# A change to a kernel

A Trainium2 kernel in raw Bass. Each change is traced through the code before it is run; then its result is given, and at the end why.

## The inputs

From the reference program:

~~~python
D_MODEL = 1024
BATCH = 1
SEQ = 256
DEPTH = 2
N_A_LAYERS = DEPTH // 2
N_B_LAYERS = DEPTH - N_A_LAYERS
HEAD_DIM = 64
A_HEADS = D_MODEL // (2 * HEAD_DIM)
A_VDIM = 2 * HEAD_DIM
A_QK_WIDTH = A_HEADS * 2 * HEAD_DIM
A_V_WIDTH = A_HEADS * A_VDIM
B_HEADS = D_MODEL // HEAD_DIM
B_WIDTH = B_HEADS * HEAD_DIM
FFN_HIDDEN = 256 * ((8 * D_MODEL // 3 + 255) // 256)
BLOCK_Q = 128
NUM_BUCKETS = 32
MAX_DISTANCE = 128
N_MOD = 9
EPS = 1e-6
DEPTH_2 = 1
N_MEM = 256
SC_WIDTH = D_MODEL
SC_KERNEL = 3
CF_WIDTH = D_MODEL
CF_KERNEL = 31
XA_HEADS = 4
XA_HEAD_DIM = D_MODEL // XA_HEADS
PEER_HEADS = 8
PEER_NKEYS = 128
PEER_TOPK = 16
PEER_QDIM = 256
PEER_HALF = PEER_QDIM // 2
PEER_EXPERTS = PEER_NKEYS * PEER_NKEYS
PEER_CHUNK = 128
IN_COLS = 3 * SC_WIDTH + 2 * CF_WIDTH + 2 * D_MODEL
_drawn_inputs = setup_inputs
def setup_inputs(seed=0):
    out = dict(first_inputs(seed))
    for name, value in second_inputs(seed + 1).items():
        if name != "x":
            out[name + "_2"] = value
    return out
def setup_inputs(seed=0):
    import zlib
    import numpy as np
    out = dict(_drawn_inputs(seed))
    spreads = {}
    factors = {'norm_g': 3.036,
     'a_lambda': 4.542,
     'a_subln_g': 3.97,
     'kv_ada_b': 3.365,
     'kv_norm_g': 4.913,
     'cf_b_pw1_2': 4.069,
     'cf_conv_b_2': 2.688,
     'cf_ln_g_2': 3.91,
     'cf_ln_b_2': 4.441,
     'cf_b_pw2_2': 3.095,
     'norm_xa_g_2': 8.0,
     'norm_mem_g_2': 7.204,
     'final_norm_g_2': 8.036,
     'norm_peer_g_2': 8.0,
     'peer_u_2': 2.673}
    for name, (base, spread) in spreads.items():
        noise = np.random.default_rng([zlib.crc32(name.encode()), seed]).standard_normal(out[name].shape)
        drawn = base * np.exp(spread * noise) if base else spread * noise
        out[name] = __import__('jax').numpy.asarray(drawn.astype(out[name].dtype))
    for name, factor in factors.items():
        out[name] = (out[name] * factor).astype(out[name].dtype)
    return out
~~~

## The kernel

This version passes the check below. Parts that the changes do not touch are left out, as marked.

~~~python
import math
from contextlib import ExitStack
import numpy as np
import concourse.bass as bass
from concourse import mybir
F32 = mybir.dt.float32
F32R = mybir.dt.float32r
U32 = mybir.dt.uint32
ACT = mybir.ActivationFunctionType
ALU = mybir.AluOpType
AX = mybir.AxisListType
P = 128
D = 1024
DC = D // P
SEQ = 256
TT = SEQ // P
FFN = 256 * ((8 * D // 3 + 255) // 256)
FC = FFN // P
HD = 64
A_HEADS = D // (2 * HD)
B_HEADS = D // HD
NB = 32
# ... lines 23 to 27 left out
PH, NK, TK = 8, 128, 16
SLOTS_PER_TILE = PH * TK
# ... lines 30 to 42 left out
NORMS = [(G, MOD_L0), (G + 8, MOD_L0 + 24), (G + 16, MOD_L0 + 48), (COL["kv_norm_g"], MOD_KV),
         (G + 24, MOD_L1), (G + 32, MOD_L1 + 24), (G + 40, MOD_L1 + 48),
         (COL["final_g"], None), (COL["norm_mix_g"], None), (COL["norm_mem_g"], None),
# ... lines 46 to 52 stand in the diff
WO_TILE = WO_K * P
# ... lines 54 to 76 left out
LIN = {}
# ... lines 78 to 81 left out
LOW = []
def _plan():
    counts, unit, lows = {"a": 0, "d": 0}, 0, {"v": 0, "p": 0}
# ... lines 85 to 111 left out
        ln.unit_end, ln.freed_a, ln.freed_d = unit, counts["a"], counts["d"]
        LIN[name] = ln
# ... lines 114 to 122 left out
EARLY_TAPS = 22
# ... lines 124 to 131 stand in the diff
def eaten(n):
    return n + 1 if n < 2 * DIRECT else n - 1
def at(i, step, base):
    return base if i is None else i * step + base
class Chain:
    def __init__(self, eng, sem):
        self.eng, self.sem, self.n, self.i, self.step = eng, sem, 0, None, 0
    def __call__(self, ins, lag=0):
# ... lines 140 to 143 left out
    def enter(self, i, step):
        self.i, self.step, self.start = i, step, self.n
    def sync(self):
        self.eng.wait_ge(self.sem, at(self.i, self.step, self.n))
    def leave(self, rounds):
        assert self.n - self.start == self.step, (self.n - self.start, self.step)
        self.n = self.start + rounds * self.step
        self.i = None
def build_program(nc, a, out):
    ctx = ExitStack()
    with ctx:
        def sb(name, shape, dt=F32):
            return ctx.enter_context(nc.sbuf_tensor(name, shape, dt))
        def sem(name):
            return ctx.enter_context(nc.semaphore(name))
        arena_at = (nc.sbuf_base + 31) // 32 * 32
        KF = 1024
        RAW_AT, WH_AT, WL_AT = 0, 6 * KF, 12 * KF
        MOD_AT, HH_AT, HL_AT, SQ_AT, KS_AT, VS_AT, X_AT = (18 * KF, 22 * KF, 24 * KF, 26 * KF, 28 * KF, 30 * KF, 32 * KF)
        WORK_AT = 34 * KF
        ARENA = 48 * KF
        sb("arena", [P, ARENA])
        def place(name, at_, n, dt=F32, parts=P):
            assert at_ + n <= ARENA
            return nc.alloc_sbuf_tensor_at(name, [parts, n], dt, offset=arena_at + 4 * at_)
        def three(t, k):
            return t[:, :].rearrange("p (a b) -> p a b", a=k)
# ... lines 171 to 189 stand in the diff
        X = three(place("X", X_AT, DC * SEQ), DC)
        work = place("work", WORK_AT, 14 * KF)
        first = place("first", WORK_AT + 6 * KF, 4 * TILE)
        first_more = place("first_more", HH_AT, 2 * TILE)
        GUH = three(place("GUH", WORK_AT, FC * SEQ, F32R), FC)
        GUL = three(place("GUL", WORK_AT + FC * SEQ, FC * SEQ, F32R), FC)
# ... lines 196 to 203 left out
        ident = sb("ident", [P, P])
        ones = sb("ones", [P, P])
        mask = sb("mask", [P, SEQ])
        iota16 = sb("iota16", [P, TK])
        table = sb("table", [NB + 1, A_HEADS])
        table_rep = work[0:NB + 1, 4096:5120].rearrange("p (h n) -> p h n", h=A_HEADS)
        onehot = work[0:NB + 1, 5120:5632]
# ... lines 211 to 218 left out
        f_sum = sb("f_sum", [B_HEADS, SEQ])
        f_neg = sb("f_neg", [B_HEADS, SEQ])
        subk = mod_acc[:, 0, 0:2 * NK].rearrange("p (a n) -> p a n", a=2)
# ... lines 222 to 230 stand in the diff
            v = work[:, lo:lo + n]
            if len(shape) == 2:
                return v.rearrange("p (a b) -> p a b", a=shape[0])
            if len(shape) == 3:
                return v.rearrange("p (a b c) -> p a b c", a=shape[0], b=shape[1])
            return v
        silu = wk(2 * FC * SEQ, 512, 2, SEQ)
        graw = wk(2 * FC * SEQ + 512, 512, 2, SEQ)
        stg = wk(0, 4096, A_HEADS, 512)
        T = wk(12288, 2048, DC, SEQ)
        QT = wk(0, 2048, DC, SEQ)
# ... lines 242 to 244 left out
        LG = wk(8192, 1024, 2, 2, SEQ)
        EX = (wk(9216, 1024, 2, 2, SEQ), wk(12288, 1024, 2, 2, SEQ))
        PR = wk(10240, 1024, 2, 2, SEQ)
        PT = (wk(11264, 1024, 2, 512), wk(13312, 1024, 2, 512))
        DQ = wk(2048, 2048, DC, SEQ)
        DK = wk(4096, 2048, DC, SEQ)
# ... lines 251 to 256 left out
        Z = wk(6400, 2048, DC, SEQ)
        SG = wk(8448, 2048, DC, SEQ)
        CG = wk(10496, 2048, DC, SEQ)
        T0 = wk(12544, 512, 2, SEQ)
        T1 = wk(13056, 512, 2, SEQ)
# ... lines 262 to 268 stand in the diff
        def mr(n, a0=None, dt=None):
# ... lines 270 to 274 left out
        gfin = mr(D)
        TV = mr(256, 2 * PH)
        TI = mr(256, 2 * PH, U32)
        TIF = mr(256, 2 * PH)
        FV = mr(128, PH)
        FP = mr(128, PH, U32)
        AI = mr(128, None, U32)
        BI = mr(128, None, U32)
        AF = mr(128)
        BF = mr(128)
        I0 = mr(128)
        I1 = mr(128)
        IDX = mr(256, 2, U32)
        GT = mr(256, 2)
        DOT = mr(256, 2)
        CF = mr(256, 2)
        GS = mr(16)
        YS = mr(4)
        assert at_mr[0] <= 2 * TILE
        ps = ctx.enter_context(nc.psum_tensor("ps", [P, 8, 512], F32))
        ps_norm = ps[:, 4, 0:SEQ]
        ps_mod = ps[:, 7, 0:8]
# ... lines 297 to 307 stand in the diff
        def first_tile(n):
            if n < 4:
                return first[:, n * TILE:(n + 1) * TILE]
# ... lines 311 to 322 left out
        low = {"v": sem("low_by_vector"), "p": sem("low_by_pool")}
# ... lines 324 to 330 left out
        out_written = sem("out_written")
# ... lines 332 to 334 left out
        dve_step = sem("dve_step")
# ... lines 336 to 356 left out
        units_done = sem("units_done")
        freed = {"a": sem("freed_by_scalar"), "d": sem("freed_by_vector")}
# ... lines 359 to 383 left out
        tok_turned = sem("tok_turned")
        tok_ready = sem("tok_ready")
        sub_scores = sem("sub_scores")
        s_ready = sem("s_ready")
        gate_diff = sem("gate_diff")
        gate_exp = sem("gate_exp")
# ... lines 390 to 399 stand in the diff
        block = ctx.enter_context(nc.Block())
        @block.sync
        def _(sp):
            sp.dma_start(table[0:NB, :], a["rel_bias"]).then_inc(small_loaded, 16)
            sp.dma_start(onehot[:, :], a["onehot"]).then_inc(small_loaded, 16)
            sp.dma_start(lamp[:, :], a["a_lambda"].partition_broadcast(P).rearrange("q a n -> q (a n)")).then_inc(small_loaded, 16)
            sp.dma_start(fgate_b[:, :], a["fgate_b"]).then_inc(small_loaded, 16)
# ... lines 407 to 442 left out
            sp.wait_ge(el_ready, ESET["c3"] + DC)
            sp.dma_start(MEM, a["memT"]).then_inc(mem_loaded, 16)
            for name in ("cf_out", "mix_out"):
                tiles(name)
            for name in ("x_k", "x_v", "x_q", "x_o", "pq"):
                tiles(name)
# ... lines 449 to 455 stand in the diff
            step = Chain(pool, pool_step)
            step(nc.gpsimd.memset(ident[:, :], 0.0))
            nc.gpsimd.affine_select(out=ident[:, :], in_=ident[:, :], compare_op=ALU.not_equal, fill=1.0, base=0,
# ... lines 459 to 536 left out
            lows("attX", OT)
# ... lines 538 to 566 stand in the diff
            def freed_wait(q, i):
                if i is None:
                    e, n = FREE[q - BANKS]
                    pe.wait_ge(freed[e], n)
                    return
                e, n = FREE[q - BANKS + 2 * BODY]
                pe.wait_ge(freed[e], i * BODY + (n - BODY))
            def product(out_, whole, split, k0, k1, first, last, left=False):
                for k in range(k0, k1):
                    for n, (u, v_) in enumerate(((0, 0), (0, 1), (1, 0))):
                        ops = (whole(u, k), split(v_, k))
                        ins = mm(out_, ops[1] if left else ops[0], ops[0] if left else ops[1],
                                 start=(first and k == k0 and n == 0), stop=(last and k == k1 - 1 and n == 2))
                return ins
# ... lines 581 to 585 left out
            def feat_tile(name, t, i=None, mid=None, new=None):
# ... lines 587 to 591 left out
                src = (EH, EL) if second else (HH, HL)
                if new is not None and t == 0:
                    hi_sem, lo_sem, n0 = (eh_ready, el_ready, ESET[new]) if second else (hh_ready, hl_ready, SET[new])
                    for part in range(2):
                        for m in range(2):
                            q = ln.chunk0 + m
                            if part == 0:
                                freed_wait(q, i)
                            for k in range(DC):
# ... lines 601 to 607 stand in the diff
                    return
                for m in range(2):
                    q = ln.chunk0 + 2 * t + m
# ... lines 611 to 617 stand in the diff
                    last.then_inc(units_done, 1)
            def tok_tile(name, t, mid=None):
# ... lines 620 to 623 left out
                for m in range(TT):
                    q = ln.chunk0 + TT * t + m
# ... lines 626 to 632 stand in the diff
                pe.wait_ge(acc_ready, at(i, 2, summed(q)))
                if q >= 1:
                    pe.wait_ge(mods_ready, at(i, 2, summed(q) - 1))
                for m in range(4):
                    last = mm(ps_mod[:, m:m + 1], mod_acc[:, q % 2, m * P:(m + 1) * P], ones[:, 0:1],
# ... lines 638 to 649 left out
            def ffn(f, w_in, w_out, new, nxt, ada):
# ... lines 651 to 661 left out
                lo = LIN[w_out]
                for t in range(16):
                    g = lo.tile0 + t
                    tile_wait(g)
                    m, half = t // 2, t % 2
                    q = lo.chunk0 + m
                    if half == 0:
                        freed_wait(q, None)
# ... lines 670 to 676 stand in the diff
                        mod_sum(ada // 2 + 7 + (m - 3) // 2)
# ... lines 678 to 755 left out
            pe.wait_ge(table_ready, 1)
# ... lines 757 to 763 stand in the diff
            pe.wait_ge(mod_loaded[1], 16)
            for m in range(4):
                for k in range(DC):
                    w = mod_ring[:, (k // 4) * TILE:(k // 4 + 1) * TILE].rearrange("p (k n) -> p k n", k=4)
                    last = mm(ps_direct[:, m:m + 1], w[:, k % 4, m * P:(m + 1) * P], c_act[:, k:k + 1],
# ... lines 769 to 839 left out
            pe.wait_ge(freed["a"], LIN["x_q"].freed_a)
            pe.wait_ge(freed["d"], LIN["x_v"].freed_d)
            attention("X")
            pe.wait_ge(attn_ready, STEP_END["X"])
            residual("x_o", "attX", N_PEER)
# ... lines 845 to 856 stand in the diff
                feat_tile("pq", t, new="n11", mid=(lambda: head_scores(t - 1)) if t else None)
            head_scores(7)
            for b in range(8):
                src, t, half = (T, X)[b // 4], (b // 2) % 2, b % 2
                if b >= 2:
                    pe.wait_ge(tok_ready, b - 1)
# ... lines 863 to 868 stand in the diff
            f = nc.scalar.activation
            def split(g, i=None):
                if g >= N_TILES:
                    return
                act.wait_ge(w_loaded[g % RING], at(i, 16 * BODY // RING, 16 * (g // RING + 1)))
# ... lines 874 to 906 left out
            def norm_high(n, second=False):
                for k in range(DC):
                    act.wait_ge(t_ready, 8 * n + k + 1)
                    if second:
                        f(EH[:, k, :], T[:, k, :], ACT.Copy).then_inc(eh_ready, 1)
                    else:
                        f(HH[:, k, :], T[:, k, :], ACT.Copy).then_inc(hh_ready, 1)
            def take(name, q, dst, func=ACT.Copy, **kw):
# ... lines 915 to 921 stand in the diff
                def slot_(t, i=None):
# ... lines 923 to 925 left out
# ... lines 926 to 932 stand in the diff
                    split(ln.tile0 + t + 3, i)
                split(ln.tile0 + 2)
                with act.Fori(0, 3) as i:
# ... lines 936 to 940 left out
                lo = LIN[w_out]
# ... lines 942 to 1004 left out
            f(c_act[:, :], col("c", 0, DC), ACT.Silu).then_inc(c_ready, 1)
            act.wait_ge(lam_sum_ready, 1)
# ... lines 1007 to 1013 stand in the diff
            norm_root(0)
            act.wait_ge(freed["a"], 6)
            act.wait_ge(freed["d"], 2)
            act.dma_start(bias_rows.rearrange("h (p j) -> p h j", p=P), stg).then_inc(rows_written, 16)
# ... lines 1018 to 1165 left out
            norm_high(N_PEER)
# ... lines 1167 to 1173 stand in the diff
                for q in (2 * t, 2 * t + 1):
                    take("pq", q, QP[:, q, :])
# ... lines 1176 to 1178 left out
            for b in range(8):
                dst = (HTOK, XTOK)[b // 4]
                act.wait_ge(tok_turned, b + 1)
                f(dst[:, (b // 2) % 2, (b % 2) * 512:(b % 2 + 1) * 512], ps[:, b % 2, :], ACT.Copy).then_inc(tok_ready, 1)
            def gates_exp(n):
# ... lines 1184 to 1201 stand in the diff
            v = nc.vector
            def split(g, i=None):
                if g < N_TILES and LOW[g][0] == "v":
                    dve.wait_ge(hi_ready, at(i, BODY, g + 1))
                    v.tensor_tensor(slot(w_lo, g), slot(raw, g), f32(slot(w_hi, g)), ALU.subtract
                                    ).then_inc(low["v"], 1)
# ... lines 1208 to 1245 left out
            def norm(n, src, name=None, mods_done=None, dst=None):
# ... lines 1247 to 1255 left out
                def low(k):
# ... lines 1257 to 1263 left out
                if m0 is not None:
                    for k in range(DC):
                        low(k)
            def take(name, q, op):
# ... lines 1268 to 1274 stand in the diff
                def slot_(t, i=None):
# ... lines 1276 to 1282 left out
                    q = ln.chunk0 + 2 * t + 1
# ... lines 1284 to 1290 stand in the diff
                        step.enter(i, 4 * 3)
                    for t in range(BODY):
                        slot_(t, i)
# ... lines 1294 to 1299 left out
                lo = LIN[w_out]
# ... lines 1301 to 1376 left out
            dve.sem_inc(vec_consts, 1)
# ... lines 1378 to 1381 left out
            step(v.tensor_tensor(lam_prod[:, :, :], lp[:, :, 0, :], lp[:, :, 1, :], ALU.mult))
# ... lines 1383 to 1389 stand in the diff
            step(v.tensor_tensor(lam_vec[:, 1:2], lam_exp[:, 1:2], lam_exp[:, 0:1], ALU.subtract))
            step(v.tensor_scalar(lam_vec[:, 1:2], lam_vec[:, 1:2], -LAM_INIT, None, ALU.add))
# ... lines 1392 to 1515 left out
            for t in range(4):
                split(LIN["cf_out"].tile0 + t + 2)
# ... lines 1518 to 1524 stand in the diff
            residual("mix_out")
# ... lines 1526 to 1536 left out
                split(LIN["x_q"].tile0 + t + 2)
# ... lines 1538 to 1666 stand in the diff
    exact = NB // 2
# ... lines 1668 to 1690 left out
    pairs = [m + half * FC for m in range(FC) for half in range(2)]
# ... lines 1692 to 1736 left out
~~~

## The check

Each version is built for the chip and then run in the instruction-level simulator with its race detector on. The run must end, and the outputs must be finite and agree with the reference within bounds. A version can fail by a data race, a semaphore race, a deadlock, NaN or inf, wrong values, a read of memory that it has not written, or a refusal by the build. The simulator fills memory that was never written with NaN and refuses most reads of bytes that still belong to an earlier tile.

## Change 1, to the kernel above

~~~diff
--- before.py
+++ after.py
@@ -46,7 +46,8 @@
          (COL["norm_xa_g"], None), (COL["norm_peer_g"], None)]
 N_FINAL, N_MIX, N_MEM, N_XA, N_PEER = 7, 8, 9, 10, 11
 RING = 3
-BANKS = 3
+OUT_BANKS = (0, 1, 2, 3, 5, 6)
+BANKS = len(OUT_BANKS)
 BODY = 6
 TILE = DC * 2 * P
 WO_K = FC // 2
@@ -124,8 +125,22 @@
 GROUP = 16
 HALF = PH // 2
 N_GROUPS = SLOTS_PER_TILE // GROUP
+ROW_SLOTS = 32
+MATRIX_ROWS = sorted([*range(0, 27, 2), 9, 19])
+DIAGS = len(MATRIX_ROWS)
+ROUNDS = SLOTS_PER_TILE // ROW_SLOTS
+def _consumers():
+    out, counts = [], {"d": 0, "t": 0}
+    for n in range(2 * TT * SLOTS_PER_TILE):
+        values = (n // SLOTS_PER_TILE) % 2 == 1
+        e = "t" if values and n % ROW_SLOTS in MATRIX_ROWS else "d"
+        counts[e] += 1
+        out.append((e, counts[e]))
+    return out
+ROW_USE = _consumers()
 PRESUM = {n: k + 1 for k, n in enumerate([1, 2, 3, 5, 6, N_FINAL, N_XA, N_PEER])}
 PRE = 6
+LOWS_IN_ALL = {e: max(n for e_, n in LOW if e_ == e) for e in "vp"}
 LOW_STEP = {e: sum(LOW[g][0] == e for g in range(BODY)) for e in "vp"}
 def summed(q):
     return q + 1 if q < DIRECT else q
@@ -171,19 +186,24 @@
         raw = place("raw", RAW_AT, RING * TILE)
         w_hi = place("w_hi", WH_AT, RING * TILE, F32R)
         w_lo = place("w_lo", WL_AT, RING * TILE, F32R)
-        rows_ring = place("rows_ring", RAW_AT, GROUP * D)
-        YO = three(place("YO", RAW_AT + GROUP * D, TT * D), TT)
+        rows_ks = place("rows_ks", KS_AT, 2 * D)
+        rows_low = place("rows_low", RAW_AT, 18 * D)
+        rows_hh = place("rows_hh", HH_AT + D, D)
+        rows_high = place("rows_high", WORK_AT + 7 * KF, 7 * D)
+        rows_x = place("rows_x", X_AT, 2 * D)
+        rows_s = place("rows_s", WORK_AT, 2 * D)
+        ROWS = ([(rows_ks, k) for k in range(2)] + [(rows_low, k) for k in range(18)] + [(rows_hh, 0)]
+                + [(rows_high, k) for k in range(7)] + [(rows_x, k) for k in range(2)] + [(rows_s, k) for k in range(2)])
+        diag = three(place("diag", HL_AT, DIAGS * P), DIAGS)
         mod_ring = place("mod_ring", MOD_AT, 2 * TILE)
         HH = three(place("HH", HH_AT, DC * SEQ, F32R), DC)
         HL = three(place("HL", HL_AT, DC * SEQ, F32R), DC)
-        YACC = three(place("YACC", HH_AT, 2 * D), 2)
-        junk = three(place("junk", HL_AT, 2 * D), 2)
+        YODD = place("YODD", HH_AT, D)
         SQ = three(place("SQ", SQ_AT, DC * SEQ), DC)
         XTOK = three(place("XTOK", SQ_AT, TT * D), TT)
         KS = three(place("KS", KS_AT, DC * SEQ), DC)
         bias = KS
         EH = three(place("EH", KS_AT, DC * SEQ, F32R), DC)
-        CA2 = three(place("CA2", KS_AT, PH * TK * TK), PH)
         VS = three(place("VS", VS_AT, TT * D), TT)
         EL = three(place("EL", VS_AT, DC * SEQ, F32R), DC)
         HTOK = three(place("HTOK", VS_AT, TT * D), TT)
@@ -222,9 +242,6 @@
         nmax = sb("nmax", [P, 2, 4])
         rowsum = sb("rowsum", [P, 2, 4])
         rscale = sb("rscale", [P, 2, 4])
-        stage = sb("stage", [P, 2, GROUP], U32)
-        dot16 = sb("dot16", [P, GROUP])
-        coef16 = sb("coef16", [P, GROUP])
         eps = sb("eps", [P, 1])
         act_scratch = sb("act_scratch", [P, 1])
         def wk(lo, n, *shape):
@@ -262,7 +279,8 @@
         ZB = wk(13568, 256)
         S = (wk(0, 2048, 2 * PH, NK), wk(2048, 2048, 2 * PH, NK))
         S2 = wk(4096, 2048, 2 * PH, NK)
-        CA = wk(6144, 2048, PH, TK * TK)
+        CA = wk(6144, 512, 2, TK * TK)
+        CA2 = wk(6656, 512, 2, TK * TK)
         NS = HALF * TK
         QP = wk(8192, 4096, 2 * PH, SEQ)
         at_mr = [0]
@@ -297,11 +315,15 @@
         ps_direct = ps[:, 6, 0:4]
         ps_s = (ps[:, 5:7, :], ps[:, 2:5:2, :])
         PT_BANK = (7, 3)
-        ps_f = ps[0:B_HEADS, 5, 0:SEQ]
+        ps_f = ps[0:B_HEADS, 4, 0:SEQ]
+        SUBKEY_BANK = (4, 7)
         SUB_BANK = (1, 3, 0, 2)
         bias_rows = nc.dram_tensor("bias_rows", (A_HEADS, P * 512), F32).ap()
         def col(name, k=0, n=1):
             return prm[:, COL[name] + k:COL[name] + k + n]
+        def row_slot(n):
+            ring_, k = ROWS[n % ROW_SLOTS]
+            return ring_[:, k * D:(k + 1) * D]
         def slot(ring_, g, width=None):
             lo = (g % RING) * TILE
             return ring_[:, lo:lo + (TILE_WIDTH[g] if width is None else width)]
@@ -390,10 +412,13 @@
         idx_ready = sem("idx_ready")
         dots_ready = sem("dots_ready")
         gelu_ready = sem("gelu_ready")
-        staged = sem("staged")
-        row_loaded = [sem(f"row_loaded{s}") for s in range(GROUP)]
-        rows_free = sem("rows_free")
-        rows_asked = sem("rows_asked")
+        cf_ready = sem("cf_ready")
+        diag_ready = sem("diag_ready")
+        row_loaded = [sem(f"row_loaded{s}") for s in range(ROW_SLOTS)]
+        rows_used = {"d": sem("rows_used_by_vector"), "t": sem("rows_used_by_tensor")}
+        x_summed = sem("x_summed")
+        zeros_ready = sem("zeros_ready")
+        sums_done = sem("sums_done")
         y_ready = sem("y_ready")
         yroot_ready = sem("yroot_ready")
         yo_ready = sem("yo_ready")
@@ -449,7 +474,7 @@
             sp.dma_start(gfin, a["final_norm_g"].partition_broadcast(P).rearrange("q a n -> q (a n)")).then_inc(gfin_loaded, 16)
             for t in range(TT):
                 sp.wait_ge(yo_ready, t + 1)
-                sp.dma_start(out[t], YO[:, t, :]).then_inc(out_written, 16)
+                sp.dma_start(out[t], XTOK[:, t, :]).then_inc(out_written, 16)
             sp.wait_ge(out_written, 16 * TT)
         @block.gpsimd
         def _(pool):
@@ -538,29 +563,31 @@
             presums(N_PEER)
             lows("n11", T)
             splits("pq")
-            pool.wait_ge(units_done, LIN["pq"].unit_end)
-            def gather(t, part, first, pairs):
-                rows = (a["peer_u"], a["peer_v"])[part]
-                seg = 2 * t + part
-                with pool.Fori(0, pairs) as i:
-                    for g in range(2):
-                        group = seg * N_GROUPS + first + g
-                        lo = i * (2 * GROUP) + (first + g) * GROUP
-                        nc.gpsimd.tensor_copy(stage[:, g, :], IDX[:, t, bass.ds(lo, GROUP)]).then_inc(staged, 1)
-                        pool.wait_ge(staged, i * 2 + (group + 1))
-                        for j in range(GROUP):
-                            if j % 4 == 0:
-                                pool.wait_ge(rows_free, i * (2 * GROUP) + (group * GROUP + j + 4))
-                                pool.sem_inc(rows_asked, 1)
-                            pool.indirect_dma_start(
-                                out=rows_ring[:, j * D:(j + 1) * D], out_offset=None, in_=rows,
-                                in_offset=bass.IndirectOffsetOnAxis(ap=stage[:, g, j:j + 1], axis=0),
-                            ).then_inc(row_loaded[j], 16)
-            for t in range(TT):
-                for half in range(2):
-                    pool.wait_ge(idx_ready, 2 * t + half + 1)
-                    gather(t, 0, half * N_GROUPS // 2, N_GROUPS // 4)
-                gather(t, 1, 0, N_GROUPS // 2)
+            for n in range(2 * TT * SLOTS_PER_TILE):
+                seg, slot_ = n // SLOTS_PER_TILE, n % SLOTS_PER_TILE
+                t, rows = seg // 2, (a["peer_u"], a["peer_v"])[seg % 2]
+                if seg % 2 == 0 and slot_ % (HALF * TK) == 0:
+                    pool.wait_ge(idx_ready, 2 * t + slot_ // (HALF * TK) + 1)
+                if n == 2:
+                    for e in "vp":
+                        pool.wait_ge(low[e], LOWS_IN_ALL[e])
+                if n == 8:
+                    pool.wait_ge(units_done, LIN["pq"].unit_end)
+                if n == 22:
+                    pool.wait_ge(sub_scores, TT * PH)
+                if n == 26:
+                    pool.wait_ge(tok_turned, 4)
+                if n == 28:
+                    pool.wait_ge(tok_turned, 8)
+                if n == 30:
+                    pool.wait_ge(idx_ready, 2)
+                if n >= ROW_SLOTS and n % 2 == 0:
+                    for e, used in dict(ROW_USE[k] for k in (n - ROW_SLOTS, n - ROW_SLOTS + 1)).items():
+                        pool.wait_ge(rows_used[e], used)
+                pool.indirect_dma_start(
+                    out=row_slot(n), out_offset=None, in_=rows,
+                    in_offset=bass.IndirectOffsetOnAxis(ap=IDX[:, t, slot_:slot_ + 1], axis=0),
+                ).then_inc(row_loaded[n % ROW_SLOTS], 16)
         @block.tensor
         def _(pe):
             mm, turn = nc.tensor.matmul, nc.tensor.transpose
@@ -601,7 +628,7 @@
                                 if m == 0:
                                     pe.wait_ge((hi_sem, lo_sem)[part], n0 + k + 1)
                                 for u in range(2 - part):
-                                    last = mm(ps[:, q % BANKS, 0:SEQ], w[u][:, k, m * P:(m + 1) * P], src[part][:, k, :],
+                                    last = mm(ps[:, OUT_BANKS[q % BANKS], 0:SEQ], w[u][:, k, m * P:(m + 1) * P], src[part][:, k, :],
                                               start=(part == 0 and k == 0 and u == 0), stop=(part == 1 and k == DC - 1))
                             if part == 1:
                                 last.then_inc(units_done, 1)
@@ -611,7 +638,7 @@
                     freed_wait(q, i)
                     if m == 1 and mid is not None:
                         mid()
-                    o = ps[:, q % BANKS, 0:SEQ]
+                    o = ps[:, OUT_BANKS[q % BANKS], 0:SEQ]
                     wk_ = lambda u, k: w[u][:, k, m * P:(m + 1) * P]
                     xk_ = lambda u, k: src[u][:, k, :]
                     last = product(o, wk_, xk_, 0, DC, True, True)
@@ -626,7 +653,7 @@
                     freed_wait(q, None)
                     if m == 1 and mid is not None:
                         mid()
-                    product(ps[:, q % BANKS, 0:2 * P], lambda u, k: w[u][:, k, :],
+                    product(ps[:, OUT_BANKS[q % BANKS], 0:2 * P], lambda u, k: w[u][:, k, :],
                             lambda u, k: (HH, HL)[u][:, k, m * P:(m + 1) * P], 0, DC, True, True, left=True
                             ).then_inc(units_done, 1)
             def mod_sum(q, i=None):
@@ -670,7 +697,7 @@
                     if m == 0:
                         pe.wait_ge(hidden_lo, 2 + FC * f + WO_K * (half + 1))
                     w = wparts(g)
-                    product(ps[:, q % BANKS, 0:SEQ], lambda u, k: w[u][:, k - WO_K * half, :],
+                    product(ps[:, OUT_BANKS[q % BANKS], 0:SEQ], lambda u, k: w[u][:, k - WO_K * half, :],
                             lambda u, k: (GUH, GUL)[u][:, k, :], WO_K * half, WO_K * (half + 1), half == 0, half == 1
                             ).then_inc(units_done, 1)
                     if more and half == 0 and m in (3, 5):
@@ -757,7 +784,7 @@
             for h in range(A_HEADS):
                 if h >= BANKS:
                     freed_wait(h, None)
-                mm(ps[:, h % BANKS, :], table_rep[:, h, :], onehot, start=True, stop=True).then_inc(units_done, 1)
+                mm(ps[:, OUT_BANKS[h % BANKS], :], table_rep[:, h, :], onehot, start=True, stop=True).then_inc(units_done, 1)
             norm_sum(0)
             pe.wait_ge(c_ready, 1)
             pe.wait_ge(mod_loaded[0], 16)
@@ -845,12 +872,12 @@
             def head_scores(h):
                 pe.wait_ge(freed["a"], FREE[LIN["pq"].chunk0 + 2 * h + 1][1])
                 for t in range(TT):
-                    if h >= 2:
-                        pe.wait_ge(s_ready, 2 * (h - 2) + t + 1)
+                    if h >= 1:
+                        pe.wait_ge(s_ready, 2 * (h - 1) + t + 1)
                     if h == 0 and t == 0:
                         pe.wait_ge(sub_loaded, 16)
                     for p_ in range(2):
-                        last = mm(ps[:, 3 + 2 * (h % 2) + t, p_ * NK:(p_ + 1) * NK], QP[:, 2 * h + p_, t * P:(t + 1) * P],
+                        last = mm(ps[:, SUBKEY_BANK[t], p_ * NK:(p_ + 1) * NK], QP[:, 2 * h + p_, t * P:(t + 1) * P],
                                   subk[:, p_, :], start=True, stop=True)
                     last.then_inc(sub_scores, 1)
             for t in range(8):
@@ -863,6 +890,24 @@
                 for c in range(4):
                     last = turn(ps[:, b % 2, c * P:(c + 1) * P], src[:, 4 * half + c, t * P:(t + 1) * P], ident[:, :])
                 last.then_inc(tok_turned, 1)
+            pe.wait_ge(tok_ready, 8)
+            pe.wait_ge(s_ready, 2 * PH)
+            for t in range(TT):
+                for c in range(2):
+                    last = mm(ps[:, 2 * t + c, :], ident[:, :], XTOK[:, t, c * 512:(c + 1) * 512], start=True, stop=False)
+                last.then_inc(x_summed, 1)
+                with pe.Fori(0, ROUNDS) as i:
+                    for d, k in enumerate(MATRIX_ROWS):
+                        pe.wait_ge(diag_ready, i * DIAGS + (t * ROUNDS * DIAGS + d + 1))
+                        pe.wait_ge(row_loaded[k], i * 16 + 16 * ((2 * t + 1) * ROUNDS + 1))
+                        for c in range(2):
+                            last = mm(ps[:, 2 * t + c, :], diag[:, d, :], row_slot(k)[:, c * 512:(c + 1) * 512],
+                                      start=False, stop=False)
+                        last.then_inc(rows_used["t"], 1)
+                pe.wait_ge(zeros_ready, 1)
+                for c in range(2):
+                    last = mm(ps[:, 2 * t + c, 0:P], mask[:, 0:P], mask[:, 0:P], start=False, stop=True)
+                last.then_inc(sums_done, 1)
         @block.scalar
         def _(act):
             step = Chain(act, act_step)
@@ -915,7 +960,7 @@
                 q = LIN[name].chunk0 + q
                 act.wait_ge(units_done, CHUNK_UNIT[q])
                 assert FREE[q][0] == "a"
-                f(dst, ps[:, q % BANKS, 0:SEQ], func, **kw).then_inc(freed["a"], 1)
+                f(dst, ps[:, OUT_BANKS[q % BANKS], 0:SEQ], func, **kw).then_inc(freed["a"], 1)
             def ffn(n, w_in, w_out, nxt, ada):
                 ln = LIN[w_in]
                 more = ada is not None
@@ -926,7 +971,7 @@
                     q = ln.chunk0 + 2 * t
                     act.wait_ge(units_done, at(i, 2 * BODY, CHUNK_UNIT[q]))
                     act.wait_ge(freed["d"], at(i, BODY, FREE[q + 1][1] - 2))
-                    f(silu[:, t % 2, :], ps[:, q % BANKS, 0:SEQ], ACT.Silu).then_inc(freed["a"], 1)
+                    f(silu[:, t % 2, :], ps[:, OUT_BANKS[q % BANKS], 0:SEQ], ACT.Silu).then_inc(freed["a"], 1)
                     act.wait_ge(freed["d"], at(i, BODY, FREE[q + 1][1]))
                     dst = GUH[:, t, :] if i is None else GUH[:, bass.ds(i * BODY + t, 1), :].rearrange("p a n -> p (a n)")
                     f(dst, graw[:, t % 2, :], ACT.Copy).then_inc(hidden_hi, 1)
@@ -1007,7 +1052,7 @@
             f(lam_exp[:, :], lam_sum[:, :], ACT.Exp).then_inc(lam_exp_ready, 1)
             for h in (0, 2, 4, 5, 6, 7):
                 act.wait_ge(units_done, h + 1)
-                f(stg[:, h, :], ps[:, h % BANKS, :], ACT.Copy).then_inc(freed["a"], 1)
+                f(stg[:, h, :], ps[:, OUT_BANKS[h % BANKS], :], ACT.Copy).then_inc(freed["a"], 1)
             act.wait_ge(x_loaded, 16)
             for k in range(DC):
                 square(0, k)
@@ -1167,7 +1212,7 @@
             def sub_copies(h):
                 for t in range(TT):
                     act.wait_ge(sub_scores, 2 * h + t + 1)
-                    f(S[t][:, 2 * h:2 * h + 2, :].rearrange("p a n -> p (a n)"), ps[:, 3 + 2 * (h % 2) + t, 0:2 * NK],
+                    f(S[t][:, 2 * h:2 * h + 2, :].rearrange("p a n -> p (a n)"), ps[:, SUBKEY_BANK[t], 0:2 * NK],
                       ACT.Copy).then_inc(s_ready, 1)
             for t in range(8):
                 split(LIN["pq"].tile0 + t + 2)
@@ -1184,18 +1229,28 @@
                 t, cs = n // 2, slice(n % 2 * HALF * TK, (n % 2 + 1) * HALF * TK)
                 act.wait_ge(gate_diff, n + 1)
                 f(GT[:, t, cs], GT[:, t, cs], ACT.Exp).then_inc(gate_exp, 1)
+            def diagonals(t):
+                for k in range(SLOTS_PER_TILE):
+                    if k % ROW_SLOTS not in MATRIX_ROWS:
+                        continue
+                    used = ROW_USE[(2 * t + 1) * SLOTS_PER_TILE + k][1]
+                    if used > DIAGS:
+                        act.wait_ge(rows_used["t"], used - DIAGS)
+                    f(diag[:, (used - 1) % DIAGS, :], ident[:, :], ACT.Copy, scale=CF[:, t, k:k + 1]).then_inc(diag_ready, 1)
             gates_exp(0)
             gates_exp(1)
             for t in range(TT):
-                if t:
-                    gates_exp(3)
                 act.wait_ge(dots_ready, t + 1)
                 f(DOT[:, t, :], DOT[:, t, :], ACT.Gelu).then_inc(gelu_ready, 1)
+                act.wait_ge(cf_ready, t + 1)
+                diagonals(t)
                 if t == 0:
                     gates_exp(2)
                 act.wait_ge(y_ready, t + 1)
-                step(f(YO[:, t, :], YACC[:, 0, :], ACT.Square, accum_out=YS[:, t:t + 1]))
+                step(f(YODD[:, :], XTOK[:, t, :], ACT.Square, accum_out=YS[:, t:t + 1]))
                 f(YS[:, t:t + 1], YS[:, t:t + 1], ACT.Sqrt, scale=1.0 / D, bias=eps[:, :]).then_inc(yroot_ready, 1)
+                if t == 0:
+                    gates_exp(3)
         @block.vector
         def _(dve):
             step = Chain(dve, dve_step)
@@ -1268,7 +1323,7 @@
                 q = LIN[name].chunk0 + q
                 dve.wait_ge(units_done, CHUNK_UNIT[q])
                 assert FREE[q][0] == "d"
-                op(ps[:, q % BANKS, 0:SEQ]).then_inc(freed["d"], 1)
+                op(ps[:, OUT_BANKS[q % BANKS], 0:SEQ]).then_inc(freed["d"], 1)
             def ffn(n, w_in, w_out, gate0, ada):
                 ln = LIN[w_in]
                 more = ada is not None
@@ -1284,7 +1339,7 @@
                     dve.wait_ge(units_done, at(i, 2 * BODY, CHUNK_UNIT[q]))
                     dve.wait_ge(freed["a"], at(i, BODY, FREE[q - 1][1]))
                     dve.wait_ge(hidden_lo, at(i, BODY, FC * n + t + 1))
-                    v.tensor_tensor(graw[:, t % 2, :], ps[:, q % BANKS, 0:SEQ], silu[:, t % 2, :], ALU.mult
+                    v.tensor_tensor(graw[:, t % 2, :], ps[:, OUT_BANKS[q % BANKS], 0:SEQ], silu[:, t % 2, :], ALU.mult
                                     ).then_inc(freed["d"], 1)
                 with dve.Fori(0, 3) as i:
                     if more:
@@ -1383,7 +1438,7 @@
             v.reduce_sum(lam_sum[:, :], lam_prod[:, :, :], axis=AX.X).then_inc(lam_sum_ready, 1)
             for h in (1, 3):
                 dve.wait_ge(units_done, h + 1)
-                v.tensor_copy(stg[:, h, :], ps[:, h % BANKS, :]).then_inc(freed["d"], 1)
+                v.tensor_copy(stg[:, h, :], ps[:, OUT_BANKS[h % BANKS], :]).then_inc(freed["d"], 1)
             dve.wait_ge(prm_loaded, 16)
             dve.wait_ge(c_ready, 1)
             dve.wait_ge(lam_exp_ready, 1)
@@ -1518,7 +1573,7 @@
                 for q in (2 * t, 2 * t + 1):
                     qq = LIN["cf_out"].chunk0 + q
                     dve.wait_ge(units_done, CHUNK_UNIT[qq])
-                    step(v.scalar_tensor_tensor(CG[:, q, :], ps[:, qq % BANKS, 0:SEQ], col("b_pw2", q), CG[:, q, :],
+                    step(v.scalar_tensor_tensor(CG[:, q, :], ps[:, OUT_BANKS[qq % BANKS], 0:SEQ], col("b_pw2", q), CG[:, q, :],
                                                 ALU.add, ALU.mult))
                     v.tensor_tensor(SG[:, q, :], SG[:, q, :], CG[:, q, :], ALU.add).then_inc(freed["d"], 1)
             norm(N_MEM, MEM)
@@ -1538,129 +1593,160 @@
             attention("X")
             residual("x_o")
             norm(N_PEER, X)
+            def post(ins):
+                ins.then_inc(dve_step, 1)
+                step.n += 1
+            def need(lag=0):
+                dve.wait_ge(dve_step, step.n - lag)
             def head_best(t, h):
+                hps = (2 * h, 2 * h + 1)
+                s_, ca, ca2 = S[t], CA[:, h % 2, :], CA2[:, h % 2, :]
                 dve.wait_ge(s_ready, 2 * h + t + 1)
-                hps = (2 * h, 2 * h + 1)
-                s_ = S[t]
                 for hp in hps:
-                    step(v.max(TV[:, hp, 0:8], s_[:, hp, :]), lag=1)
+                    need(1)
+                    post(v.max(TV[:, hp, 0:8], s_[:, hp, :]))
+                yield
                 for hp in hps:
-                    step(v.max_index(TI[:, hp, 0:8], TV[:, hp, 0:8], s_[:, hp, :]), lag=1)
-                    step(v.match_replace(S2[:, hp, :], TV[:, hp, 0:8], s_[:, hp, :], -3.0e38), lag=1)
+                    need(1)
+                    post(v.max_index(TI[:, hp, 0:8], TV[:, hp, 0:8], s_[:, hp, :]))
+                    need(1)
+                    post(v.match_replace(S2[:, hp, :], TV[:, hp, 0:8], s_[:, hp, :], -3.0e38))
+                    yield
                 for hp in hps:
-                    step(v.max(TV[:, hp, 8:16], S2[:, hp, :]), lag=1)
+                    need(1)
+                    post(v.max(TV[:, hp, 8:16], S2[:, hp, :]))
+                yield
                 for hp in hps:
-                    step(v.max_index(TI[:, hp, 8:16], TV[:, hp, 8:16], S2[:, hp, :]), lag=1)
+                    need(1)
+                    post(v.max_index(TI[:, hp, 8:16], TV[:, hp, 8:16], S2[:, hp, :]))
+                yield
                 pair = [P, TK, TK]
-                step(v.tensor_tensor(CA[:, h, :].rearrange("p (a b) -> p a b", a=TK),
+                need(1)
+                post(v.tensor_tensor(ca.rearrange("p (a b) -> p a b", a=TK),
                                      TV[:, 2 * h, :].unsqueeze(2).broadcast_to(pair),
                                      TV[:, 2 * h + 1, :].unsqueeze(1).broadcast_to(pair), ALU.add))
-                step(v.max(FV[:, h, 0:8], CA[:, h, :]))
-                step(v.max_index(FP[:, h, 0:8], FV[:, h, 0:8], CA[:, h, :]), lag=1)
-                step(v.match_replace(CA2[:, h, :], FV[:, h, 0:8], CA[:, h, :], -3.0e38))
-                step(v.max(FV[:, h, 8:16], CA2[:, h, :]))
-                step(v.max_index(FP[:, h, 8:16], FV[:, h, 8:16], CA2[:, h, :]))
+                yield
+                need()
+                post(v.max(FV[:, h, 0:8], ca))
+                yield
+                need()
+                post(v.max_index(FP[:, h, 0:8], FV[:, h, 0:8], ca))
+                post(v.match_replace(ca2, FV[:, h, 0:8], ca, -3.0e38))
+                yield
+                need()
+                post(v.max(FV[:, h, 8:16], ca2))
+                yield
+                need()
+                post(v.max_index(FP[:, h, 8:16], FV[:, h, 8:16], ca2))
+                yield
             def choose(t, half):
                 hs = slice(half * HALF, (half + 1) * HALF)
                 hp2 = slice(2 * half * HALF, 2 * (half + 1) * HALF)
                 n_ = HALF * TK
                 cs = slice(half * n_, (half + 1) * n_)
-                v.tensor_copy(TIF[:, hp2, :], TI[:, hp2, :])
+                fp = FP[:, hs, :].rearrange("p h k -> p (h k)")
+                need()
                 v.tensor_tensor(GT[:, t, cs].rearrange("p (h k) -> p h k", h=HALF), FV[:, hs, :],
                                 FV[:, hs, 0:1].broadcast_to([P, HALF, TK]), ALU.subtract).then_inc(gate_diff, 1)
-                fp = FP[:, hs, :].rearrange("p h k -> p (h k)")
-                v.tensor_scalar(AI[:, cs], fp, 4, None, ALU.logical_shift_right)
-                step(v.tensor_scalar(BI[:, cs], fp, TK - 1, None, ALU.bitwise_and))
-                v.tensor_copy(AF[:, cs], AI[:, cs])
-                step(v.tensor_copy(BF[:, cs], BI[:, cs]))
+                post(v.tensor_copy(TIF[:, hp2, :], TI[:, hp2, :]))
+                post(v.tensor_scalar(AI[:, cs], fp, 4, None, ALU.logical_shift_right))
+                post(v.tensor_scalar(BI[:, cs], fp, TK - 1, None, ALU.bitwise_and))
+                yield
+                need()
+                post(v.tensor_copy(AF[:, cs], AI[:, cs]))
+                post(v.tensor_copy(BF[:, cs], BI[:, cs]))
                 tif = TIF[:, hp2, :].rearrange("p (h s) k -> p h s k", s=2)
-                for src, side, dst, room in ((AF, 0, I0, S[t]), (BF, 1, I1, S2)):
-                    eq = room[:, hp2, :].rearrange("p a n -> p (a n)").rearrange("p (c j) -> p c j", c=n_)
-                    step(v.tensor_tensor(eq, src[:, cs].unsqueeze(2).broadcast_to([P, n_, TK]),
+                eqs = [room[:, hp2, :].rearrange("p a n -> p (a n)").rearrange("p (c j) -> p c j", c=n_) for room in (S[t], S2)]
+                e4s = [eq.rearrange("p (h k) j -> p h k j", h=HALF) for eq in eqs]
+                yield
+                for src, eq in zip((AF, BF), eqs):
+                    need(1)
+                    post(v.tensor_tensor(eq, src[:, cs].unsqueeze(2).broadcast_to([P, n_, TK]),
                                          iota16[:, :].unsqueeze(1).broadcast_to([P, n_, TK]), ALU.is_equal))
-                    e4 = eq.rearrange("p (h k) j -> p h k j", h=HALF)
-                    step(v.tensor_tensor(e4, e4, tif[:, :, side, :].unsqueeze(2).broadcast_to([P, HALF, TK, TK]), ALU.mult))
-                    step(v.reduce_sum(dst[:, cs], eq, axis=AX.X))
+                    yield
+                for side in range(2):
+                    need(1)
+                    post(v.tensor_tensor(e4s[side], e4s[side], tif[:, :, side, :].unsqueeze(2).broadcast_to([P, HALF, TK, TK]),
+                                         ALU.mult))
+                    yield
+                for dst, eq in zip((I0, I1), eqs):
+                    need(1)
+                    post(v.reduce_sum(dst[:, cs], eq, axis=AX.X))
+                    yield
+                need()
                 v.scalar_tensor_tensor(IDX[:, t, cs], I0[:, cs], float(NK), I1[:, cs], ALU.mult, ALU.add
                                        ).then_inc(idx_ready, 1)
+                yield
+            def search(t):
+                for h in range(PH):
+                    yield from head_best(t, h)
+                    if h % HALF == HALF - 1:
+                        yield from choose(t, h // HALF)
             def gates(t):
                 gt = GT[:, t, :].rearrange("p (h k) -> p h k", h=PH)
                 dve.wait_ge(gate_exp, 2 * t + 2)
                 step(v.reduce_sum(GS[:, 8:16], gt, axis=AX.X))
                 step(v.reciprocal(GS[:, 8:16], GS[:, 8:16]))
                 step(v.tensor_tensor(gt, gt, GS[:, 8:16].unsqueeze(2).broadcast_to([P, PH, TK]), ALU.mult))
-            dve.sem_inc(rows_free, GROUP)
-            for h in range(PH):
-                head_best(0, h)
-                if h % HALF == HALF - 1:
-                    choose(0, h // HALF)
+            for _ in search(0):
+                pass
             dve.wait_ge(tok_ready, 8)
             dve.wait_ge(gfin_loaded, 16)
-            def dot(t, group, j, dst, i=None):
-                dve.wait_ge(row_loaded[j], at(i, 16, 16 * (group + 1)))
-                v.scalar_tensor_tensor(junk[:, j % 2, :], rows_ring[:, j * D:(j + 1) * D], 1.0, HTOK[:, t, :],
-                                       ALU.mult, ALU.mult, accum_out=dst).then_inc(rows_free, 1)
-                if j >= 1:
-                    dve.wait_ge(rows_free, at(i, GROUP, GROUP * (group + 1) + j))
-            def weighted(t, first, n):
-                seg = (2 * t + 1) * N_GROUPS + first
-                with dve.Fori(0, n) as i:
-                    step.enter(i, 1)
-                    step(v.tensor_copy(coef16[:, :], CF[:, t, bass.ds(i * GROUP + first * GROUP, GROUP)]))
-                    step.leave(n)
-                    for j in range(GROUP):
-                        dve.wait_ge(row_loaded[j], i * 16 + 16 * (seg + 1))
-                        y = YACC[:, j % 2, :]
-                        v.scalar_tensor_tensor(y, rows_ring[:, j * D:(j + 1) * D], coef16[:, j:j + 1], y,
-                                               ALU.mult, ALU.add).then_inc(rows_free, 1)
-                        if j >= 1:
-                            dve.wait_ge(rows_free, i * GROUP + (GROUP * (seg + 1) + j))
-                    dve.wait_ge(rows_free, i * GROUP + GROUP * (seg + 2))
-            def dots(t, first, n):
-                seg = 2 * t * N_GROUPS + first
-                with dve.Fori(0, n) as i:
-                    for j in range(GROUP):
-                        dot(t, seg, j, dot16[:, j:j + 1], i)
-                    dve.wait_ge(rows_free, i * GROUP + GROUP * (seg + 2))
-                    step.enter(i, 1)
-                    step(v.tensor_copy(DOT[:, t, bass.ds(i * GROUP + first * GROUP, GROUP)], dot16[:, :]))
-                    step.leave(n)
+            def dot(t, k):
+                n = 2 * t * SLOTS_PER_TILE + k
+                dve.wait_ge(row_loaded[n % ROW_SLOTS], 16 * (n // ROW_SLOTS + 1))
+                v.scalar_tensor_tensor(row_slot(n), row_slot(n), 1.0, HTOK[:, t, :], ALU.mult, ALU.mult,
+                                       accum_out=DOT[:, t, k:k + 1]).then_inc(rows_used["d"], 1)
+            def weighted(t, k):
+                n = (2 * t + 1) * SLOTS_PER_TILE + k
+                used = ROW_USE[n][1] - 1
+                i = used - ROW_USE[(2 * t + 1) * SLOTS_PER_TILE - 1][1]
+                y = YODD[:, :] if i % 2 else XTOK[:, t, :]
+                dve.wait_ge(row_loaded[n % ROW_SLOTS], 16 * (n // ROW_SLOTS + 1))
+                if i < 2:
+                    ins = v.tensor_scalar(y, row_slot(n), CF[:, t, k:k + 1], None, ALU.mult)
+                else:
+                    dve.wait_ge(rows_used["d"], used - 1)
+                    ins = v.scalar_tensor_tensor(y, row_slot(n), CF[:, t, k:k + 1], y, ALU.mult, ALU.add)
+                ins.then_inc(rows_used["d"], 1)
+            def finish(t):
+                dve.wait_ge(yroot_ready, t + 1)
+                step(v.reciprocal(YS[:, 2 + t:3 + t], YS[:, t:t + 1]))
+                v.scalar_tensor_tensor(XTOK[:, t, :], XTOK[:, t, :], YS[:, 2 + t:3 + t], gfin,
+                                       ALU.mult, ALU.mult).then_inc(yo_ready, 1)
+            v.memset(mask[:, :], 0.0).then_inc(zeros_ready, 1)
+            later = search(1)
             for t in range(TT):
-                if t == 0:
-                    for g in range(N_GROUPS):
-                        for j in range(GROUP):
-                            n_ = g * GROUP + j
-                            dot(t, g, j, DOT[:, t, n_:n_ + 1])
-                        dve.wait_ge(rows_free, GROUP * (g + 2))
-                        if g >= HALF:
-                            head_best(1, g - HALF)
-                else:
-                    dots(t, 0, 2)
-                    for h in range(HALF + 2, PH):
-                        head_best(1, h)
-                    choose(1, 1)
-                    dots(t, 2, N_GROUPS - 2)
+                for k in range(SLOTS_PER_TILE):
+                    dot(t, k)
+                    if t:
+                        next(later, None)
+                    if t and k == GROUP:
+                        finish(0)
+                dve.wait_ge(rows_used["d"], ROW_USE[2 * t * SLOTS_PER_TILE + SLOTS_PER_TILE - 1][1])
                 dve.sem_inc(dots_ready, 1)
                 gates(t)
-                step(v.memset(YACC[:, 0, :], 0.0))
-                step(v.memset(YACC[:, 1, :], 0.0))
+                if t == 0:
+                    for _ in range(4):
+                        next(later)
                 dve.wait_ge(gelu_ready, t + 1)
-                step(v.tensor_tensor(CF[:, t, :], DOT[:, t, :], GT[:, t, :], ALU.mult))
-                if t == 0:
-                    for part in range(N_GROUPS // 2):
-                        weighted(t, 2 * part, 2)
-                        if part < 2:
-                            head_best(1, HALF + part)
-                        if part == 2:
-                            choose(1, 0)
-                else:
-                    weighted(t, 0, N_GROUPS)
-                step(v.tensor_tensor(YACC[:, 0, :], YACC[:, 0, :], YACC[:, 1, :], ALU.add))
-                v.tensor_tensor(YACC[:, 0, :], YACC[:, 0, :], XTOK[:, t, :], ALU.add).then_inc(y_ready, 1)
-                dve.wait_ge(yroot_ready, t + 1)
-                step(v.reciprocal(YS[:, 2 + t:3 + t], YS[:, t:t + 1]))
-                v.scalar_tensor_tensor(YO[:, t, :], YACC[:, 0, :], YS[:, 2 + t:3 + t], gfin,
-                                       ALU.mult, ALU.mult).then_inc(yo_ready, 1)
+                v.tensor_tensor(CF[:, t, :], DOT[:, t, :], GT[:, t, :], ALU.mult).then_inc(cf_ready, 1)
+                dve.wait_ge(cf_ready, t + 1)
+                dve.wait_ge(x_summed, t + 1)
+                for k in range(SLOTS_PER_TILE):
+                    if k % ROW_SLOTS in MATRIX_ROWS:
+                        continue
+                    weighted(t, k)
+                    if t == 0:
+                        next(later, None)
+                        if k % 4 == 3:
+                            next(later, None)
+                dve.wait_ge(rows_used["d"], ROW_USE[(2 * t + 2) * SLOTS_PER_TILE - 1][1])
+                step(v.tensor_tensor(XTOK[:, t, :], XTOK[:, t, :], YODD[:, :], ALU.add))
+                dve.wait_ge(sums_done, t + 1)
+                v.tensor_tensor(XTOK[:, t, :], XTOK[:, t, :], ps[:, 2 * t:2 * t + 2, :].rearrange("p a b -> p (a b)"),
+                                ALU.add).then_inc(y_ready, 1)
+            finish(1)
 def relative_buckets():
     rel = 255 - np.arange(512)
     n = np.maximum(rel, 0)
~~~

### Trace

1. Diff by hunk:
 - Linear outputs move from banks 0-2 to `OUT_BANKS = (0,1,2,3,5,6)`, with BANKS=6.
 - New tables: `MATRIX_ROWS`, `ROW_USE`, `LOWS_IN_ALL`.
 - New buffers: a 32-slot row ring over dead buffers, `diag` over HL, `YODD` over HH. CA and CA2 shrink to two heads each. `stage`, `dot16` and `coef16` go.
 - `ps_f` moves from bank 5 to 4; sub-key scores go to banks 4 and 7.
 - Semaphores: `staged`, `rows_free` and `rows_asked` go; `rows_used`, `cf_ready`, `diag_ready`, `x_summed`, `zeros_ready`, `sums_done` and 32 `row_loaded` come.
 - SP stores from XTOK. Pool gathers straight from IDX. PE adds diagonal matmuls. ACT builds the diagonals. DVE turns the search into a generator interleaved with dots and weighted sums.

2. Layout, in words per partition. Slots 0-1 are KS 28K-30K; 2-19 are 0-18K; 20 is 23K-24K; 21-27 are work 7168-14336; 28-29 are X; 30-31 are work 0-2048. That is 2+18+1+7+2+2 = 32. MATRIX_ROWS has 14+2 = 16 entries, so `diag` fills 2048 words, exactly HL. YODD takes 22K-23K, beside slot 20. CA and CA2 end at 7168, where slot 21 begins. S[1] and S2 (2048-6144), HTOK, XTOK and the mod ring with IDX lie under no slot.

3. First fill of each slot.
 - n=0,1 follow idx_ready 1. That needs s_ready, hence sub-key matmuls issued after attention X, so EH/KS readers are past. `norm_high(N_PEER)` uses HH by default, not EH.
 - n=2..7 cover raw and wait for every low; a low follows `hi_ready`, so ACT's raw read is past too.
 - n=8..21 cover w_hi, w_lo, HH's second half and 7168-8192, after `units_done` of pq.
 - n=22..25 are QP words 8192-12288, after `sub_scores, TT * PH` = 16.
 - n=26,27 are T, after tok_turned 4: b=0..3 read T.
 - n=28,29 are X, after tok_turned 8.
 - n=30,31 are S[0], after idx_ready 2, when both `choose` calls have finished with that room.
 Each old reader has its wait.

4. Ring reuse. For n=32,33 the pool waits on uses of rows 0,1: d=2. Counts per t are d=128+64 and t=64. Row 160 (t=0 values, k=32) waits on rows 128 and 129: t=1 for row 128, d=129 for row 129. `dict` keeps the later count per engine. PE waits `row_loaded[k]` at 16*(4+1)=80 for t=0,i=0: segment 0 loaded each slot four times, so 80 is the fifth load. The last is t=1,i=3: 48+16*13=256, the sixteenth. Only one load per slot semaphore is in flight, because the next waits for the consumer.

5. Diagonals. The first 16 need no wait. used=17 waits `rows_used["t"]` 1 and rewrites slot 0. used=65 in t=1 waits for 49. PE waits `i*16 + t*64 + d + 1`, matching one `diag_ready` per copy. Could CF be stale? `act.wait_ge(cf_ready, t + 1)` precedes. Diagonal and row are both F32 in SBUF, and ACT takes a per-partition scale pointer.

6. PSUM sums. Banks 0,1 for t=0 and 2,3 for t=1. PE first waits tok_ready 8 and s_ready 16; pq chunks were freed before `head_scores(7)`. The identity matmul starts all 512 columns of each bank; diagonals add over the same columns, so no start clears a live sum. The closing zero matmul covers 128 columns and adds 0, since `mask` is memset and `zeros_ready` waited. The matmul with stop addresses only columns 0-127; the Trainium skill's PSUM page says `last_mm` has no effect on the hardware bits. DVE reads after `sums_done`, with one PSUM operand. PE is then at most in banks 2,3 for t=1, so no bank collides.

7. Weighted sums. i=0 writes XTOK[t] and i=1 YODD by `tensor_scalar`, so neither is read uninitialised. XTOK's PE read is closed by `x_summed`. For i=2, `used-1` is exactly the count of i=0, the last writer of the same y. For t=1, i=1 overwrites YODD, the scratch of ACT's Square; `finish(0)` at k==16 of the t=1 dots waited yroot_ready 1. The tail waits `ROW_USE[...-1]`, a d row because 31 is not in MATRIX_ROWS.

8. Search dependences. Two `max` are posted; `need(1)` proves the first before `max_index`. After mi0, mr0, mi1, mr1, `need(1)` proves mi1 and thus mr0 before S2 head 0 is read. The next wait proves mr1. CA, FV and FP use full `need()`. In `choose`, of the search's own operations `need(1)` leaves only BF outstanding when AF is read; then BF is proven with eq0 outstanding. The multiplications and reductions keep the same two-stream distance. IDX follows a full wait.

9. Progress. `head_best` yields 10 times and `choose` 9, so search(1) is 98 steps. During t=0 there are 4 + 64 + 28 = 96 (k%4==3 without 19 gives seven per round). gate_diff 3 comes at step 41 and gate_diff 4 at step 90, both before ACT needs them, and DVE's y_ready for t=0 does not wait on gates_exp(2). Steps 97 and 98 run at t=1, k=0 and 1, releasing idx_ready 4. Pool needs 4 only at k=64; dots 0 and 1 need rows under idx_ready 3. No cycle. `gates(1)` waits gate_exp 4, which ACT issues after the t=0 root and before waiting for dots_ready 2.

10. Sub-key banks. Head h waits s_ready of h-1 for the same bank. For PE in tile t calling head_scores(t-1), the copies of head t-2 need tiles only through t-1; ACT's exact placement of `sub_copies` is left out, but nothing printed forces it later. pq uses 0-3, 5 and 6, clear of 4 and 7.

11. Linears with six banks. Twelve chunks per trip is a multiple of six, so static bank indices hold in loops. `FREE[q - 6 + 12]` minus BODY gives the previous-trip count. At i=0 the wait may name another engine than the one that freed q-6, yet the first matmul also waits for hh_ready, which comes from a norm after the preceding chunks were consumed. The bias table: h=6 waits FREE[0], h=7 FREE[1].

12. Shared banks. h=5 now lies in bank 6, which `ps_direct` writes later. Between them is norm_sum(0), which needs squares that ACT issues after all its stg copies in its FIFO. Readers of ps_direct before q=11 reaches bank 6, the `ps_f` readers in bank 4, and the waits before attentions A and B (banks 3, 5, 6) are left out. Attention X prints waits on freed a and d. These stay residual risk.

13. Output. SP reads XTOK[t] after yo_ready, and nothing writes that half later. In-place `dot` overwrites its row, which no one reads afterwards before reload. IDX halves are never rewritten.

14. Weighing: no printed line yields a fault. The riskiest new access is the gather into live work memory (QP, T, X, S[0]), closed by the waits at n=22, 26, 28 and 30. What remains is bank sharing in hidden stretches and the partial stop. The forecast is a pass.

Verdict before the run: it passes the check (chance of passing: 80 in 100).

### Result

The version passed the check. It also gave the right result on a Trainium2 chip.

## Why change 1 passed

A near version deadlocked:

~~~text
DeadlockException: Deadlock detected!
simulate(): machine quiescent with 24 timeline(s) still parked — deadlock:
  core 0 I-14067: parked on SemWait { wait: SyncWait { sync_type: semaphore, id: 187, ant_name: Some("diag_ready"), wait_mode: sem_ge_reg, wait_value: None, wait_reg: Some("PE_tmp_14063") }, receive_overhead_ns: 12 }
  core 0 I-16688: parked on SemWait { wait: SyncWait { sync_type: semaphore, id: 181, ant_name: Some("gate_diff"), wait_mode: sem_ge_imm, wait_value: Some(4), wait_reg: None }, receive_overhead_ns: 8 }
[cut]
~~~

From that version to this one:

~~~diff
--- before.py
+++ after.py
@@ -1247,8 +1247,9 @@
                 if t == 0:
                     gates_exp(2)
-                    gates_exp(3)
                 act.wait_ge(y_ready, t + 1)
                 step(f(YODD[:, :], XTOK[:, t, :], ACT.Square, accum_out=YS[:, t:t + 1]))
                 f(YS[:, t:t + 1], YS[:, t:t + 1], ACT.Sqrt, scale=1.0 / D, bias=eps[:, :]).then_inc(yroot_ready, 1)
+                if t == 0:
+                    gates_exp(3)
         @block.vector
         def _(dve):
@@ -1739,5 +1740,5 @@
                     if t == 0:
                         next(later, None)
-                        if k % 4 == 0:
+                        if k % 4 == 3:
                             next(later, None)
                 dve.wait_ge(rows_used["d"], ROW_USE[(2 * t + 2) * SLOTS_PER_TILE - 1][1])
~~~

The weak spot is the coupling of `search(1)`, advanced step by step by DVE, to ACT's program order. `head_best` yields 10 times and `choose` 9, so `gate_diff` 4 is issued at step 90.

In the passing version t=0 takes 4 + 64 + 28 = 96 steps: `if k % 4 == 3:` fires for seven unmasked k per round. ACT also does `gates_exp(3)` only after the t=0 root. `finish(0)`, which waits `yroot_ready`, therefore gets its root.

In the near version `k % 4 == 0` meets `if k % ROW_SLOTS in MATRIX_ROWS: continue` for every multiple of 4 except 28. That leaves 4 extra steps, 4 + 64 + 4 = 72. The t=1 dots k=0 to 16 add 17, reaching 89, one short, and then `if t and k == GROUP:` calls `finish(0)`. ACT stands at `gates_exp(3)` before its Square and Sqrt, so each waits on the other.

The message shows the ACT side, `gate_diff` with wait_value 4. `diag_ready` on PE is a likely follower, since the t=1 diagonals never come. DVE's own wait is cut, so its part comes from the code. By count either edit alone breaks this cycle (not run). The rule, a semaphore wait ahead of its producer in a cross-engine cycle, comes from the code.

The trace in hindsight. Step 9 decided it. Its counts hold on recount: 98 steps in all, 96 during t=0, `gate_diff` 3 and 4 at steps 41 and 90. It also notes that `gate_exp` 4 follows the t=0 root. It did not pair `finish(0)` at k == 16 with the step count, where the near version falls one short.

One detail of step 8 is wrong: the sum into CA stands after `need(1)`, not a full `need()`. It is still safe, since of the search's own operations only the last `max_index`, which writes TI, can be outstanding there, and the reads of CA do follow a full `need()`.

Steps 10, 11 and 12 rest partly on left-out lines: the place of `sub_copies`, the norm behind `hh_ready`, and the readers of `ps_direct` and `ps_f`. The simulator pass settles these bank doubts for the simulator, and the chip run gave the right result too. The partial stop in step 6 did no harm in either.

To carry over. When work is interleaved by stepping a generator, count the steps reached at each blocking wait, with skipped iterations left out, and check that the semaphore increments the other engine's earlier waits need have already been issued.
